# A change to a kernel

A Trainium2 kernel in raw Bass. Each change is traced through the code before it is run; then its result is given, and at the end why.

## The inputs

From the reference program:

~~~python
D_MODEL = 1024
BATCH = 1
SEQ = 128
DEPTH = 1
DEC_BATCH = 1
DEC_SEQ = 512
PAST_LEN = 128
GRID_W = 64
EPS = 1e-6
POOL_WIDTH = 256
POOL_GROUPS = 4
POOL_WINDOWS = (2, 4, 8, 16)
HYENA_WIDTH = 256
HYENA_BANDS = 16
HYENA_EMB = 1 + 2 * HYENA_BANDS
HYENA_FFN = 64
SCONV_WIDTH = 256
NA_HEADS = 8
NA_HEAD_DIM = 64
NA_WIDTH = NA_HEADS * NA_HEAD_DIM
NA_ROWS = 8
NA_COLS = 16
QBLK_COLS = 16
KBLK_COLS = 32
CTX_QBLK = 128
N_BRANCH = 4
IN_WIDTH = POOL_WIDTH + 3 * HYENA_WIDTH + 3 * SCONV_WIDTH + 3 * NA_WIDTH
MOE_GROUPS = 4
MOE_EXPERTS_PER_GROUP = 8
MOE_TOP_K = 2
MOE_D_FF = 256
kernel_name = 'hybrid_dit_step'
~~~

The reference program's inputs, by name, type and shape:

~~~text
x_prompt: float32 [1, 128, 1024]
x_sample: float32 [1, 512, 1024]
cache_k: float32 [1, 1, 128, 8, 64]
cache_v: float32 [1, 1, 128, 8, 64]
c: float32 [1, 1024]
c_ctx: float32 [1024]
w_ada: float32 [1, 1024, 6144]
b_ada: float32 [1, 6144]
norm_mix: float32 [1, 1024]
w_in: float32 [1, 1024, 3328]
w_gate: float32 [1, 1024, 4096]
b_gate: float32 [1, 4096]
pool_w: float32 [1, 4, 64, 64]
pool_scale: float32 [1, 256]
hyena_conv: float32 [1, 3, 768]
hyena_f1: float32 [1, 33, 64]
hyena_fb1: float32 [1, 64]
hyena_f2: float32 [1, 64, 64]
hyena_fb2: float32 [1, 64]
hyena_f3: float32 [1, 64, 256]
hyena_freq: float32 [1, 64]
hyena_decay: float32 [1, 256]
hyena_bias: float32 [1, 256]
sconv_w: float32 [1, 3, 256]
na_rpb: float32 [1, 8, 15, 31]
w_br_a: float32 [1, 256, 1024]
w_br_b: float32 [1, 256, 1024]
w_br_c: float32 [1, 256, 1024]
w_br_d: float32 [1, 512, 1024]
w_out: float32 [1, 1024, 1024]
norm_ffn: float32 [1, 1024]
w_route_group: float32 [1, 1024, 4]
b_route_group: float32 [1, 4]
w_route_exp: float32 [1, 4, 1024, 8]
b_route_exp: float32 [1, 4, 8]
w_e_gate: float32 [1, 4, 8, 1024, 256]
w_e_up: float32 [1, 4, 8, 1024, 256]
w_e_down: float32 [1, 4, 8, 256, 1024]
norm_final: float32 [1024]
~~~

## The kernel

This version passes the check below. Parts that the changes do not touch are left out, as marked.

~~~python
from contextlib import ExitStack
import numpy as np
import concourse.bass as bass
from concourse import mybir
F32 = mybir.dt.float32
U32 = mybir.dt.uint32
I32 = mybir.dt.int32
ALU = mybir.AluOpType
ACT = mybir.ActivationFunctionType
AX = mybir.AxisListType
P = 128
D = 1024
KD = D // P
TC, TL = 128, 512
T = TC + TL
NT = T // P
GRID_W = 64
HEADS, HD = 8, 64
NG, NE, FF = 4, 8, 256
EXPERTS = NG * NE
EPS = 1e-6
SCALE = HD ** -0.5
NEG = -1e30
PAD = 8
CPAD = PAD
LPAD = PAD + TC + PAD
WPAD = LPAD + TL + PAD
NBL, NBC = 3 * TL // 4, 3 * TC // 4
RPB_R, RPB_C = 15, 31
BROWS = 14
RPB_PAD = 64
CAP = 100
BLOCKS = -(-T // CAP)
LIST = BLOCKS * CAP
NPAIR = 2 * T
NOV = 16
W0 = 384
CW_ = 256
CHUNKS = [256, 512, 768, 1024, 1280, 1536, 0, 1792, 2048, 2304, 2560, 2816, 3072]
V_CHUNKS = (11, 12)
CHUNK_OF = {at // P + i: c for c, at in enumerate(CHUNKS) if c < 11 for i in range(2)}
SLOT = {t: n % 8 for n, t in enumerate([2, 3, 4, 5, 6, 7, 8, 9, 10, 11, 12, 13, 0, 1])}
BRANCHES = [(0, 0, 2), (2, 2, 2), (1, 1, 2), (3, 3, 4)]
def layout(items):
    at, out = 0, {}
    for name, n in items:
        out[name] = (at, at + n)
        at += n
    out["_"] = (0, at)
    return out
CB = layout([("ident", P), ("ones", P), ("before", P), ("window", GRID_W), ("negdist", NT), ("gid", NG),
             ("eid", NE), ("slot0", EXPERTS), ("pair", 2 * NT), ("invwin", 2), ("edge", 2 * 4 * PAD),
             ("eps", 1), ("thr", BLOCKS - 1), ("blk", 2 * (BLOCKS - 1)), ("iota", NOV), ("nopair", 1)])
CV = layout([("b_ada", 48), ("norm_mix", 8), ("b_gate", 32), ("norm_ffn", 8), ("pool_scale", 2),
             ("hyena_bias", 2), ("hyena_conv", 18), ("sconv_w", 6)])
CW = layout([("c", 16), ("fb1", 1), ("fb2", 1), ("freq", 1)])
def constants():
    f = np.float32
    blob = np.zeros((P, CB["_"][1]), f)
    def put(name, v):
        blob[:v.shape[0], CB[name][0]:CB[name][1]] = v
# ... lines 62 to 70 left out
    put("gid", np.tile(np.arange(NG) - 64.0, (P, 1)))
    put("eid", np.tile(np.arange(NE) - 64.0, (P, 1)))
    put("slot0", np.tile(np.arange(EXPERTS) * float(LIST), (P, 1)))
# ... lines 74 to 85 left out
    put("thr", np.tile(CAP * (np.arange(BLOCKS - 1) + 1.0), (P, 1)))
    e, b = i[:32, None], np.arange(BLOCKS - 1)[None, :] + 1
    put("blk", np.stack([e + 0 * b, e * LIST + b * CAP], 2).reshape(32, -1))
    put("iota", np.tile(np.arange(NOV), (P, 1)))
    put("nopair", np.full((P, 1), 2.0 * NPAIR))
    def odd_dft(L):
        n = 3 * L // 2
        a = 2 * np.pi * ((2 * np.arange(n // 2)[None, :] + 1) * np.arange(n)[:, None] % (2 * n)) / (2 * n)
        fwd = np.concatenate([np.cos(a[:L]), -np.sin(a[:L])], 1)
        b = a[L // 2:L // 2 + L].T * 1.0
        inv = np.concatenate([np.cos(b), -np.sin(b)], 0) * (2.0 / n)
        return fwd.astype(f), inv.astype(f)
# ... lines 98 to 104 left out
    def embed(L):
        t = np.arange(L, dtype=f)
        w = f(2.0 * np.pi / L) * t
        bands = np.linspace(1e-4, 15, 16, dtype=f)
        a = (w[:, None] * bands).astype(f)
        return np.concatenate([(t / f(L - 1))[:, None], np.cos(a), -np.sin(a)], 1).T
    z = np.concatenate([embed(TC), embed(TL)], 1).astype(f)
    lists = np.full((EXPERTS, LIST), 2.0 * NPAIR, f)
    return {"blob": blob, "dft": dft, "z": z, "lists": lists}
def make_steps():
    s = [("vec", 1), ("ada", 0), ("f1",), ("ada", 1), ("f2",), ("vec", 0), ("adaT", 0), ("ada", 2), ("f3", 0), ("f3", 1),
         ("adaT", 1), ("ada", 3), ("nrm",), ("adaT", 2), ("adaT", 3)]
    s += [("xT", t) for t in range(NT)]
    s += [("p", t) for t in (2, 3, 4, 5, 6, 7, 8, 9, 10, 11)] + [("uT", 0), ("uT", 1)]
    s += [("p", t) for t in (12, 13, 0, 1)] + [("dft", k) for k in range(4)]
    s += [("p", t) for t in range(14, 22)] + [("pw", 0), ("pw", 1), ("idft", 0), ("idft", 1)]
    s += [("v", t) for t in range(NT)] + [("krow",), ("ckT",)]
    n = 0
    for b in range(len(BRANCHES)):
        for dj in range(KD):
            att = n < 4 * NT
            if att:
                s += [("S", 2 * n), ("S", 2 * n + 1)]
            if 0 < n <= 4 * NT:
                s += [("OT", n - 1)]
            s += [("gate", b, dj)]
            if att:
                s += [("PT", 2 * n), ("PT", 2 * n + 1)]
            s += [("br", b, dj)]
            if att:
                s += [("O", n)]
            if n % 3 == 2 and n < 18:
                s += [("ada", 4 + n // 3)]
            if n % 3 == 0 and 0 < n <= 18:
                s += [("adaT", 3 + n // 3)]
            n += 1
        if b == 2:
            s += [("rows",)]
    for t in range(NT):
        s += [("out", t)]
        if t >= 1:
            s += [("hT", t - 1)]
        if t >= 2:
            s += [("route", t - 2)]
    s += [("hT", NT - 1), ("route", NT - 2), ("route", NT - 1)]
    s += [("ada", 10), ("pos",), ("count",), ("further",), ("lists",), ("ada", 11), ("turn",), ("adaT", 10),
          ("adaT", 11), ("rows2",)]
    return s
STEPS = make_steps()
AT = {s: n for n, s in enumerate(STEPS)}
assert len(AT) == len(STEPS)
def loads_of(step):
    k = step[0]
    if k == "ada":
        return [("ada", step[1], h) for h in range(2)]
    if k == "p":
        return [("win", CHUNK_OF[step[1]])]
    if k == "v":
        return [("win", c) for c in V_CHUNKS]
    if k == "gate":
        return [("gate", step[1], step[2] // 2)]
    if k == "br":
        return [("branch", step[1], i) for i in range(BRANCHES[step[1]][2] // 2)]
    if k == "out":
        return [("wout", i) for i in range(KD // 2)]
    return []
RING, HELD = 4, 2
SLOTF = 2048
LAST = {}
# ... lines 174 to 176 left out
LOADS = list(LAST.items())
PLACE, _used = {}, [[] for _ in range(RING + HELD)]
# ... lines 179 to 182 left out
    PLACE[_name] = (_slot, len(_used[_slot]) + 1, _used[_slot][-1] if _used[_slot] else None)
    _used[_slot].append(_last)
def job(m):
    n = m // 2
    return 2 * (n // NT) + m % 2, n % NT
def build(nc, I, O):
    with ExitStack() as ctx:
        def sb(name, n, parts=P, dt=F32):
            return ctx.enter_context(nc.sbuf_tensor(name, [parts, n], dt))
        def sem(name):
            return ctx.enter_context(nc.semaphore(name))
# ... lines 194 to 196 left out
        ada = sb("ada", 48 * 2)
        mod = sb("mod", 8 * KD)
        scT = sb("scT", 16)
# ... lines 200 to 204 left out
        RA = sb("hT_region", KD * T)
        RR = sb("ring_region", (RING + HELD) * SLOTF)
        RY = sb("mixer_region", 6 * T)
        RQ = sb("qkv_region", 12 * T)
        RP = sb("padded_region", 8 * WPAD)
        RD = sb("dft_region", 8 * NBL + 2 * NBC + 6 * TL + 2 * TC)
        RB = sb("bias_region", 2 * BROWS * GRID_W)
        RH = sb("hyena_region", 8800)
        def c_(name, parts=P):
            return cb[0:parts, CB[name][0]:CB[name][1]]
        def v_(name):
            return colv[:, CV[name][0]:CV[name][1]]
        ident = c_("ident")
        hT = RA[:, :].rearrange("p (k t) -> p k t", k=KD)
        ring = [RR[:, SLOTF * s:SLOTF * (s + 1)] for s in range(RING + HELD)]
# ... lines 220 to 232 left out
        decay = RQ[:, NT * D + T + 640:NT * D + T + 896]
        pt = RP[:, :].rearrange("p (s t) -> p s t", s=8)
        fl_n = 4 * 2 * NBL
        adr = [[RD[0:2, 512 * i:512 * (i + 1)] for i in range(2)],
               [RD[0:2, KD * T + 512 * i:KD * T + 512 * (i + 1)] for i in range(2)],
               [RQ[0:2, 512 * i:512 * (i + 1)] for i in range(2)]]
        def ada_row(c):
            return adr[0 if c < 4 else 1 if c < 10 else 2][c % 2]
        FLt = RD[:, 0:fl_n].rearrange("p (k f) -> p k f", k=4)
        FC = RD[:, fl_n:fl_n + 2 * NBC]
        il = fl_n + 2 * NBC
        IL = RD[:, il:il + 6 * TL].rearrange("p (k t) -> p k t", k=6)
        IC = RD[:, il + 6 * TL:il + 6 * TL + 2 * TC].rearrange("p (k t) -> p k t", k=2)
        merged = RD[:, 0:KD * T].rearrange("p (k t) -> p k t", k=KD)
        UF = RH[:, 0:2560].rearrange("p (t c) -> p t c", t=NT)
# ... lines 248 to 263 left out
        gate = RP[:, 4 * T:6 * T].rearrange("p (i t) -> p i t", i=2)
# ... lines 265 to 267 left out
        rowb = RH[:, 0:8 * D].rearrange("p (i d) -> p i d", i=8)
        h2row = RY[:, 0:2 * D].rearrange("p (i d) -> p i d", i=2)
        junk = RY[:, 2 * D:3 * D]
        g2rows = RQ[0:16, 2 * D:2 * D + P]
        pwb = ctx.enter_context(nc.sbuf_tensor("pool_w_blocks", [P, 2, P], F32))
        wA = small[:, 0:5]
        wB = small[:, 5:10]
# ... lines 275 to 278 left out
        def take(n):
            nonlocal b0
            b0 += n
            return RP[:, b0 - n:b0]
# ... lines 283 to 300 left out
        pair_ps = [ctx.enter_context(nc.psum_tensor(f"pair{i}", [P, 1024], F32)) for i in range(4)]
        rows_d = nc.dram_tensor("mod_rows", [64, P], F32, kind="Internal").ap()
        hid_d = nc.dram_tensor("h2_pairs", [NPAIR, D], F32, kind="Internal").ap()
        out_d = nc.dram_tensor("moe_pairs", [NPAIR, D], F32, kind="Internal").ap()
        rpb_d = nc.dram_tensor("rpb_by_column", [HEADS * RPB_R, GRID_W, GRID_W], F32, kind="Internal").ap()
        list_d = nc.dram_tensor("slot_lists", [EXPERTS * LIST, 1], F32, kind="Internal").ap()
# ... lines 307 to 311 left out
                             "pw_in", "route_in", "nfin_in"))
        rows_out, rows_in, list_init, list_out, idx_in = (
            sem(n) for n in ("rows_out", "rows_in", "list_init", "list_out", "idx_in"))
        rpb_out, cond_in, g2_out, g2_in = sem("rpb_out"), sem("cond_in"), sem("g2_out"), sem("g2_in")
        h2_out = [sem(f"h2_out{i}") for i in range(2)]
        x_again, kv_out, y_out = sem("x_again"), sem("kv_out"), sem("y_out")
        dve_own, act_own, pool_own = sem("dve_own"), sem("act_own"), sem("pool_own")
        (vec_done, scT_done, ssq_done, rms_done, xn_done, mod1_done, sin_in, sin_out, env_done, filt_done,
         abs_done, conv_done, u_done, hs_done, ysp_done, ya_pooled, yb_done, yc_done, padded_read, bias_ready01,
         bias_ready, exp_in, exp_out, merged_add, orow_done, mod_done, x1_done, ssq2_done, rms2_done,
         h2a_done, h2_done, gexp_in, gexp_out, mask_done, slots_done, flags_done, sel_done, list_ready) = (
            sem(n) for n in ("vec_done", "scT_done", "ssq_done", "rms_done", "xn_done", "mod1_done", "sin_in",
# ... lines 324 to 327 left out
                             "mask_done", "slots_done", "flags_done", "sel_done", "list_ready"))
        def ps(step):
            return pair_ps[AT[step] % 4]
        def computed(eng, step):
            eng.wait_ge(psum_full[AT[step] % 4], AT[step] // 4 + 1)
        def drained(eng, step):
            eng.wait_ge(psum_free[AT[step] % 4], AT[step] // 4 + 1)
        def frees(ins, step):
            ins.then_inc(psum_free[AT[step] % 4], 1)
        def loaded(eng, name):
            slot, nth, _ = PLACE[name]
            eng.wait_ge(ring_full[slot], 16 * nth)
            return ring[slot]
        class Own:
            def __init__(self, eng, s):
                self.eng, self.s, self.n = eng, s, 0
            def put(self, ins):
                self.n += 1
                ins.then_inc(self.s, 1)
            def wait(self):
                self.eng.wait_ge(self.s, self.n)
            def link(self, ins):
                self.put(ins)
                self.wait()
        wsets = [(RA[:, 0:2048], RA[:, 2048:4096], RD[:, 0:2048]),
                 (RD[:, 2048:4096], RD[:, 4096:6144], RH[:, 6144:8192]),
                 (RR[:, 0:2048], RR[:, 2048:4096], RR[:, 4096:6144]),
                 (RR[:, 6144:8192], RR[:, 8192:10240], RR[:, 10240:12288])]
        wsets = [(a.rearrange("p (k f) -> p k f", k=KD), b.rearrange("p (k f) -> p k f", k=KD),
                  c.rearrange("p (k n) -> p k n", k=2)) for a, b, c in wsets]
        SETS = len(wsets)
        BUFS = 4
# ... lines 360 to 365 left out
        w_full = [sem(f"expert_weights{i}") for i in range(SETS)]
        xg_full = [sem(f"gathered{i}") for i in range(BUFS)]
# ... lines 368 to 374 left out
        MX, MG, MD = pair_ps[0], pair_ps[1], pair_ps[2]
# ... lines 376 to 380 left out
        def n_further(eng):
            eng.wait_ge(list_ready, 1)
            return eng.value_load(ovi[0:1, 2 * NOV:2 * NOV + 1].bitcast(I32), min_val=0, max_val=NOV)
        @block.sync
        def _(sp):
            w_in, w_gate, w_out, w_ada = I["w_in"][0], I["w_gate"][0], I["w_out"][0], I["w_ada"][0]
            sp.dma_start(cb[:, :], I["blob"]).then_inc(blob_in, 16)
            for name, _ in LOADS:
# ... lines 389 to 408 left out
                if name == ("ada", 1, 1):
                    sp.dma_start(xrow[:, 0, :], I["x_prompt"][0]).then_inc(x_in, 16)
                    sp.dma_start(xrow[:, 1:NT, :], I["x_sample"][0].rearrange("(t p) d -> p t d", p=P)
                                 ).then_inc(x_in, 16)
                if name == ("branch", 3, 1):
                    computed(sp, ("O", 4 * NT - 1))
                    sp.wait_ge(kv_out, 32)
                    sp.dma_start(x1[:, 0, :], I["x_prompt"][0]).then_inc(x_again, 16)
                    sp.dma_start(x1[:, 1:NT, :], I["x_sample"][0].rearrange("(t p) d -> p t d", p=P)
                                 ).then_inc(x_again, 16)
            wg = I["w_e_gate"].rearrange("l g e (p k) f -> (l g e) p k f", p=P)
            wu = I["w_e_up"].rearrange("l g e (p k) f -> (l g e) p k f", p=P)
            wd = I["w_e_down"].rearrange("l g e (k p) n -> (l g e) p k n", p=P)
            def load_expert(e, s, done):
                for dst, src in zip(wsets[s], (wg, wu, wd)):
                    sp.dma_start(dst, src[e] if isinstance(e, int) else
                                 src[bass.ds(e, 1)].rearrange("a p k n -> (a p) k n")).then_inc(done, 16)
            computed(sp, ("route", NT - 1))
            load_expert(0, 0, w_full[0])
            sp.wait_ge(h2_done, NT)
            load_expert(1, 1, w_full[1])
            computed(sp, ("ada", 11))
            sp.wait_ge(xg_full[0], 16)
            load_expert(2, 2, w_full[2])
            load_expert(3, 3, w_full[3])
            with sp.Fori(1, EXPERTS // SETS) as i:
                for s in range(SETS):
                    sp.wait_ge(dn_full, i * SETS + (s + 1 - SETS))
                    load_expert(i * SETS + s, s, w_full[s])
            n = n_further(sp)
            sp.wait_ge(dn_full, EXPERTS)
            with sp.If(n > 0):
                with sp.Fori(0, n) as i:
                    sp.wait_ge(dn_full, EXPERTS + i)
                    e = sp.value_load(ovi[0:1, bass.ds(i, 1)].bitcast(I32), min_val=0, max_val=EXPERTS - 1)
                    load_expert(e, 0, ov_w)
            sp.wait_ge(scatters_done, 1)
            for t in range(NT):
                for s in range(2):
# ... lines 448 to 456 left out
        def _(pool):
# ... lines 458 to 486 left out
            def load_bias(h, done):
                for half in range(2):
                    at = h * RPB_R + 1 - half
                    src = rpb_d[at:at + BROWS].rearrange("r q c -> q r c")
                    pool.dma_start(bias[h][64 * half:64 * half + 64, :].rearrange("p (s c) -> p s c", s=BROWS),
                                   src).then_inc(done, 16)
            def mask_bias(h):
                w = c_("window").unsqueeze(1).to_broadcast([P, BROWS, GRID_W])
                b = bias[h].rearrange("p (s c) -> p s c", s=BROWS)
                return pool.tensor_tensor(b, b, w, ALU.add)
# ... lines 497 to 515 left out
            def mod_rows():
                computed(pool, ("O", 4 * NT - 1))
                drained(pool, ("rows",))
                pool.dma_start(rows_d[16:64, :], junk[0:48, 0:P]).then_inc(rows_out, 16)
                pool.wait_ge(rows_out, 16)
                rv = rows_d.rearrange("(i k) c -> i (k c)", k=KD)
                for i in range(2, 8):
                    pool.dma_start(rowb[:, i, :], rv[i].partition_broadcast(P)).then_inc(rows_in, 16)
            def router_weights():
                pool.dma_start(wroute[:, :, 0:NG], I["w_route_group"][0].rearrange("(k p) n -> p k n", p=P)
                               ).then_inc(route_in, 16)
                for g in range(NG):
                    pool.dma_start(wroute[:, :, NG + NE * g:NG + NE * (g + 1)],
                                   I["w_route_exp"][0, g].rearrange("(k p) n -> p k n", p=P)).then_inc(route_in, 16)
                pool.dma_start(rbias[:, 0:NG], I["b_route_group"][0].partition_broadcast(P)).then_inc(route_in, 16)
                pool.dma_start(rbias[:, NG:36], I["b_route_exp"][0].rearrange("g e -> (g e)").partition_broadcast(P)
                               ).then_inc(route_in, 16)
# ... lines 533 to 539 left out
            for t in range(NT):
                k = 0 if t == 0 else 1
                pool.wait_ge(h2a_done, t + 1)
                if t == 0:
                    pool.wait_ge(rows_in, 96)
                pool.tensor_tensor(h2row[:, t % 2, :], h2row[:, t % 2, :], rowb[:, 6 + k, :], ALU.add
                                   ).then_inc(h2_done, 1)
                pool.wait_ge(h2_done, t + 1)
                for s in range(2):
                    pool.dma_start(hid_d[s * T + t * P:s * T + (t + 1) * P, :], h2row[:, t % 2, :]
                                   ).then_inc(h2_out[t % 2], 16)
            pool.dma_start(fin_n, I["norm_final"].partition_broadcast(P)).then_inc(nfin_in, 16)
            for t in range(NT):
                computed(pool, ("hT", t))
# ... lines 554 to 557 left out
            for n in range(2 * NT):
                pool.indirect_dma_start(list_d, bass.IndirectOffsetOnAxis(ap=slotu[:, n:n + 1].bitcast(U32), axis=0),
                                        c_("pair")[:, n:n + 1], None).then_inc(list_out, 16)
            pool.wait_ge(list_out, 32 * NT)
            pool.dma_start(idxrow[0:EXPERTS, 0:CAP],
                           list_d.rearrange("(e t) a -> e (t a)", e=EXPERTS)[:, 0:CAP]).then_inc(idx_in, 16)
            def gather(e, b, idx_ap):
                pool.indirect_dma_start(xg[b], None, hid_d, bass.IndirectOffsetOnAxis(ap=idx_ap, axis=0),
                                        bounds_check=NPAIR - 1, oob_is_err=False).then_inc(xg_full[b], 16)
            def scatter(b, idx_ap):
                pool.indirect_dma_start(out_d, bass.IndirectOffsetOnAxis(ap=idx_ap, axis=0), yg[b], None,
                                        bounds_check=NPAIR - 1, oob_is_err=False).then_inc(y_sent[b], 16)
# ... lines 570 to 572 left out
            pool.wait_ge(h2_out[1], 32 * 2)
            pool.wait_ge(pool_own, own.n)
            for e in range(BUFS):
                gather(e, e, idxu[0:CAP, e:e + 1])
            def block_of(e, u):
                if e + BUFS <= EXPERTS:
                    pool.wait_ge(xT_full, e + 1)
                    gather(e + BUFS, u, idxu[0:CAP, e + BUFS:e + BUFS + 1])
                pool.wait_ge(dn_free, e + 1)
                scatter(u, idxu[0:CAP, e:e + 1])
            drained(pool, ("rows2",))
            pool.dma_start(rows_d[0:16, :], g2rows).then_inc(g2_out, 16)
            pool.wait_ge(g2_out, 16)
            for i in range(2):
                pool.dma_start(rowb[:, i, :],
                               rows_d[KD * i:KD * (i + 1), :].rearrange("k c -> (k c)").partition_broadcast(P)
                               ).then_inc(g2_in, 16)
            for e in range(EXPERTS):
                block_of(e, e % BUFS)
            def step_over():
                pool.sem_inc(pool_steps, 1)
            n = n_further(pool)
            for u in range(BUFS):
                pool.wait_ge(y_sent[u], 16 * EXPERTS // BUFS)
            pool.wait_ge(xg_full[0], 16 * (EXPERTS // BUFS + 1))
            with pool.If(n > 0):
                with pool.Fori(0, n) as i:
                    at = pool.value_load(ovi[0:1, bass.ds(i + NOV, 1)].bitcast(I32), min_val=0,
                                         max_val=EXPERTS * LIST - CAP)
                    pool.dma_start(idxo[0:CAP, 0:1], list_d[bass.ds(at, CAP), :]).then_inc(ov_idx_in, 16)
                    pool.wait_ge(ov_idx_ready, i + 1)
                    step_over()
# ... lines 605 to 607 left out
                    scatter(0, idxo[0:CAP, 1:2].bitcast(U32))
                    pool.wait_ge(y_sent[0], i * 16 + (16 * EXPERTS // BUFS + 16))
            pool.sem_inc(scatters_done, 1)
            pool.wait_ge(g2_in, 32)
            for t in range(NT):
                a = fin_d[t][:, 0, :]
                pool.wait_ge(fin_sum, t + 1)
                pool.tensor_tensor(a, a, rowb[:, min(t, 1), :], ALU.mult).then_inc(fin_g2, 1)
        @block.scalar
        def _(act):
            own = Own(act, act_own)
            act.wait_ge(pool_own, 1)
            act.dma_start(vrows[1][0:8, :], I["c_ctx"].rearrange("(r c) -> r c", c=P)).then_inc(cond_in, 16)
            act.dma_start(vrows[1][8:16, :], I["c"][0].rearrange("(r c) -> r c", c=P)).then_inc(cond_in, 16)
            for n, name in enumerate(("hyena_fb1", "hyena_fb2", "hyena_freq")):
                act.dma_start(vrows[1][16 + n:17 + n, 0:64], I[name]).then_inc(cond_in, 16)
            def squares():
                act.wait_ge(x_in, 32)
                for t in range(NT):
                    own.put(act.activation(RA[:, D * t:D * (t + 1)], xrow[:, t, :], ACT.Square,
                                           accum_out=ssq[:, t:t + 1]))
                own.wait()
                act.activation(rms, ssq, ACT.Sqrt, bias=c_("eps"), scale=1.0 / D).then_inc(rms_done, 1)
            def vec(i):
                st = ("vec", i)
                computed(act, st)
                n = (CV if i == 0 else CW)["_"][1]
                frees(act.activation((colv if i == 0 else colw)[:, 0:n], ps(st)[:, 0:n], ACT.Copy), st)
                if i == 1:
                    drained(act, st)
                    act.activation(scT[:, :], colw[:, 0:16], ACT.Silu).then_inc(scT_done, 1)
# ... lines 639 to 652 left out
            for st in STEPS:
                k = st[0]
                if k == "vec":
                    vec(st[1])
                elif k == "ada":
                    c = st[1]
                    computed(act, st)
                    if c in (4, 5):
                        computed(act, ("idft", 1))
                    frees(act.activation(ada_row(c), ps(st)[0:2, 0:512], ACT.Copy), st)
                    if c == 2:
                        squares()
# ... lines 665 to 749 left out
            def turned(e, u, first=False):
                act.wait_ge(xT_full, e + 1)
                if not first:
                    act.wait_ge(gu_full, e - 1)
                act.activation(xgT[u % 2][:, :, 0:CAP], MX[:, :].rearrange("p (k b) -> p k b", k=KD)[:, :, 0:CAP],
                               ACT.Copy).then_inc(xT_free, 1)
            def silu(e, u, first=False):
                act.wait_ge(gu_full, e + 1)
                if not first:
                    act.wait_ge(gu_free, e - 1)
                act.activation(sil[u % 2][:, :, 0:CAP],
                               MG[:, 0:512].rearrange("p (f b) -> p f b", f=4)[:, 0:2, 0:CAP], ACT.Silu
                               ).then_inc(sil_done, 1)
# ... lines 763 to 788 left out
        def _(dve):
# ... lines 790 to 793 left out
            def normalise():
                dve.wait_ge(rms_done, 1)
                link(dve.reciprocal(rstd, rms))
                for t in range(NT):
                    ts(xrow[:, t, :], xrow[:, t, :], rstd[:, t:t + 1], None, ALU.mult).then_inc(xn_done, 1)
            def conv3(dst, src, w):
                n = WPAD - 2 * PAD
                link(ts(dst[:, PAD:PAD + n], src[:, PAD - 1:PAD - 1 + n], w[0], None, ALU.mult))
                link(stt(dst[:, PAD:PAD + n], src[:, PAD:PAD + n], w[1], dst[:, PAD:PAD + n], ALU.mult, ALU.add))
                return stt(dst[:, PAD:PAD + n], src[:, PAD + 1:PAD + 1 + n], w[2], dst[:, PAD:PAD + n], ALU.mult,
                           ALU.add)
            def both(ap):
                return (ap[:, CPAD:CPAD + TC], ap[:, LPAD:LPAD + TL])
# ... lines 807 to 826 left out
                def taps(r):
                    return [w[:, 6 * k + r:6 * k + r + 1] for k in range(3)]
# ... lines 829 to 837 left out
            def short_conv(c):
                for t in (8 + c, 10 + c, 12 + c):
                    drained(dve, ("p", t))
                xc, bg, cg = (pt[:, SLOT[t + c], :] for t in (8, 10, 12))
                w = v_("sconv_w")
                link(tt(xc, xc, cg, ALU.mult))
                link(conv3(cg, xc, [w[:, 2 * k + c:2 * k + c + 1] for k in range(3)]))
                for s, d in enumerate((yT[:, 4 + c, 0:TC], yT[:, 4 + c, TC:T])):
                    tt(d, both(bg)[s], both(cg)[s], ALU.mult).then_inc(yc_done, 1)
            def pool_mixer(j):
                drained(dve, ("p", j))
                u = pt[:, SLOT[j], :]
                A, B = cvt[:, 0, :], cvt[:, 1, :]
# ... lines 851 to 888 left out
            def hyena_out(c):
                st = ("idft", c)
                computed(dve, st)
                outs = (yT[:, 2 + c, 0:TC], yT[:, 2 + c, TC:T])
                put(ts(outs[0], ps(st)[:, W0:W0 + TC], nrm[:, 2 * c:2 * c + 1], None, ALU.mult))
                frees(ts(outs[1], ps(st)[:, W0 + TC:1024], nrm[:, 2 * c + 1:2 * c + 2], None, ALU.mult), st)
                drained(dve, st)
                for s in range(2):
                    put(stt(outs[s], both(uc[:, c, :])[s], v_("hyena_bias")[:, c:c + 1], outs[s], ALU.mult, ALU.add))
                own.wait()
                put(tt(outs[0], outs[0], both(x0[:, c, :])[0], ALU.mult))
                tt(outs[1], outs[1], both(x0[:, c, :])[1], ALU.mult).then_inc(yb_done, 1)
# ... lines 901 to 924 left out
            def attention_out(n):
                st = ("O", n)
                computed(dve, st)
                dve.wait_ge(exp_out, 2 * n + 2)
                if n:
                    drained(dve, ("O", n - 1))
                link(dve.reciprocal(rsum, expsum))
                if n >= 1:
                    computed(dve, ("OT", n - 1))
                put(ts(orow[:, 0:HD], ps(st)[:, 0:HD], rsum[:, 0:1], None, ALU.mult))
                frees(ts(orow[:, HD:P], ps(st)[:, HD:P], rsum[:, 1:2], None, ALU.mult), st)
            def merge(b, dj):
                st = ("br", b, dj)
                n = b * KD + dj
                computed(dve, st)
                drained(dve, ("gate", b, dj))
                if b == 0:
                    if n == 0:
                        computed(dve, ("idft", 1))
                    frees(tt(merged[:, dj, :], ps(st)[:, W0:1024], gate[:, n % 2, :], ALU.mult), st)
                    return
                if n > KD:
                    dve.wait_ge(merged_add, n - KD)
                frees(tt(gtmp, ps(st)[:, W0:1024], gate[:, n % 2, :], ALU.mult), st)
            def ada_columns(c):
                st = ("adaT", c)
                computed(dve, st)
                b = v_("b_ada")[:, 4 * c:4 * c + 4].unsqueeze(2).to_broadcast([P, 4, 2])
                if c == 0:
                    drained(dve, ("vec", 0))
                frees(tt(ada[:, 8 * c:8 * c + 8].rearrange("p (m k) -> p m k", k=2),
                         ps(st)[:, 0:8].rearrange("p (m k) -> p m k", k=2), b, ALU.add), st)
            def col(part, k):
                return ada[:, 16 * part:16 * part + 16].rearrange("p (m k) -> p k m", k=2)[:, k, :]
            for st in STEPS:
# ... lines 960 to 962 left out
                elif k == "f3":
# ... lines 964 to 970 left out
                    f = UF[:, ts_:ts_ + n, 256:512]
                    stt(env[:, ts_:ts_ + n, :], f, -1.0, f, ALU.mult, ALU.max).then_inc(abs_done, 1)
                elif k == "nrm":
                    computed(dve, st)
                    frees(dve.reciprocal(nrm, ps(st)[:, 0:4]), st)
                elif k == "adaT":
                    if st[1] == 2:
                        normalise()
                    ada_columns(st[1])
                    if st[1] == 3:
                        drained(dve, st)
                        for kind in range(2):
                            stt(a1[:, kind, :], col(1, kind), 1.0, v_("norm_mix"), ALU.add, ALU.mult
                                ).then_inc(mod1_done, 1)
                elif k == "xT":
                    t = st[1]
                    kind = 0 if t == 0 else 1
                    dve.wait_ge(mod1_done, 2)
# ... lines 989 to 1009 left out
                elif k == "O":
                    attention_out(st[1])
                elif k == "br":
                    merge(st[1], st[2])
                elif k == "rows":
                    mv = mod[:, :].rearrange("p (i m) -> p i m", m=KD)
                    drained(dve, ("adaT", 9))
                    for kind in range(2):
                        put(dve.tensor_copy(mv[:, 2 + kind, :], col(2, kind)))
                        put(stt(mv[:, 4 + kind, :], col(4, kind), 1.0, v_("norm_ffn"), ALU.add, ALU.mult))
                        dve.tensor_copy(mv[:, 6 + kind, :], col(3, kind)).then_inc(mod_done, 1)
                    computed(dve, st)
                    frees(dve.tensor_copy(junk[0:48, 0:P], ps(st)[0:48, 0:P]), st)
                elif k == "rows2":
                    mv = mod[:, :].rearrange("p (i m) -> p i m", m=KD)
                    drained(dve, ("adaT", 11))
                    put(dve.tensor_copy(mv[:, 0, :], col(5, 0)))
                    dve.tensor_copy(mv[:, 1, :], col(5, 1)).then_inc(mod_done, 1)
                    computed(dve, st)
                    frees(dve.tensor_copy(g2rows, ps(st)[0:16, 0:P]), st)
                elif k == "out":
                    t = st[1]
                    kind = 0 if t == 0 else 1
                    computed(dve, st)
                    if t == 0:
                        dve.wait_ge(rows_in, 96)
                        dve.wait_ge(x_again, 32)
                        dve.wait_ge(rows_out, 16)
                    tmp = h2row[:, t % 2, :]
                    if t >= 2:
# ... lines 1040 to 1058 left out
                    def first_max(vals, top, n, ids, scratch, out):
                        link(dve.tensor_reduce(top, vals, AX.X, ALU.max))
                        link(tt(out, vals, top.unsqueeze(2).to_broadcast([P, NT, n]), ALU.is_equal))
                        idb = ids.unsqueeze(1).to_broadcast([P, NT, n])
                        link(tt(scratch, out, idb, ALU.mult))
                        link(dve.tensor_reduce(r5[11], scratch, AX.X, ALU.min))
                        link(tt(out, r5[11].unsqueeze(2).to_broadcast([P, NT, n]), idb, ALU.is_equal))
# ... lines 1066 to 1128 left out
            def hidden(e, u, first=False):
                dve.wait_ge(sil_done, e + 1)
                if not first:
                    dve.wait_ge(dn_full, e - 1)
                tt(hid[u % 2][:, :, 0:CAP], MG[:, 512:1024].rearrange("p (f b) -> p f b", f=4)[:, 0:2, 0:CAP],
                   sil[u % 2][:, :, 0:CAP], ALU.mult).then_inc(gu_free, 1)
            def result(e, u, i, first=False):
                dve.wait_ge(dn_full, e + 1)
                if not first:
                    dve.wait_ge(y_sent[u], i * 16)
                dve.tensor_copy(yg[u], MD[0:CAP, :]).then_inc(dn_free, 1)
# ... lines 1140 to 1179 left out
        def _(pe):
            mm = pe.matmul
            def wide(ps_, lhsT, rhs, start, stop, m=P):
                mm(ps_[0:m, W0:W0 + TC], lhsT, rhs[:, 0:TC], start=start, stop=stop)
                return mm(ps_[0:m, W0 + TC:1024], lhsT, rhs[:, TC:T], start=start, stop=stop)
            def turn(out, in_, n=P):
                return pe.transpose(out, in_, ident[0:n, 0:n])
            def attention_s(m):
                h, t = job(m)
                a, j = HD * (h % 2), h // 2
                q = qT[a:a + HD, j, P * t:P * (t + 1)]
                keys = kT[a:a + HD, j, 0:TC] if t == 0 else ckT[a:a + HD, j, :]
                ins = mm(p_[:, W0:W0 + TC], q, keys, start=True, stop=True)
                if t:
                    ins = mm(p_[:, W0 + TC:1024], q, kT[a:a + HD, j, TC:T], start=True, stop=True)
                return ins
            for n, st in enumerate(STEPS):
# ... lines 1197 to 1221 left out
                            for t in tl:
                                ins = mm(p_[:, 2 * c + kind:2 * c + kind + 1], env[:, t, P * c:P * (c + 1)],
                                         c_("ones")[:, 0:1], start=(t == tl[0]), stop=(t == tl[-1]))
                elif k == "ada":
                    if st[1] == 0:
                        pe.wait_ge(scT_done, 1)
                    sc = scT[:, :].rearrange("p (c k) -> p k c", c=2)
# ... lines 1229 to 1241 left out
                        ins = turn(p_[:, P * kt:P * (kt + 1)], xrow[:, t, P * kt:P * (kt + 1)])
                elif k == "p":
                    t = st[1]
                    w = loaded(pe, loads_of(st)[0]).rearrange("p (k n) -> p k n", k=KD)
                    at = P * t - CHUNKS[CHUNK_OF[t]]
                    if t == 2:
                        for t_ in range(NT):
# ... lines 1249 to 1326 left out
                    ins = turn(p_[:, 0:P], orow)
                elif k == "gate":
                    b, dj = st[1:]
                    w = loaded(pe, loads_of(st)[0]).rearrange("p (k n) -> p k n", k=KD)
                    at = P * (dj % 2)
                    for kt in range(KD):
                        ins = wide(p_, w[:, kt, at:at + P], hT[:, kt, :], kt == 0, kt == KD - 1)
# ... lines 1334 to 1348 left out
                        src = (yaT, ycT, ybT, qT)[b][:, min(i, 1) if b < 3 else i, :]
                        ins = wide(p_, w[:, i % 2, P * dj:P * (dj + 1)], src, i == 0, i == kb - 1)
                elif k == "rows":
                    pe.wait_ge(mod_done, 2)
                    ins = turn(p_[0:48, 0:P], mod[:, 16:64])
                elif k == "rows2":
                    pe.wait_ge(mod_done, 3)
                    ins = turn(p_[0:16, 0:P], mod[:, 0:16])
                elif k == "out":
                    t = st[1]
                    if t == 0:
# ... lines 1360 to 1406 left out
            def turn_x(e, u, arrivals):
                pe.wait_ge(xg_full[u], arrivals)
                if not isinstance(e, int) or e:
                    pe.wait_ge(xT_free, e)
                for kt in range(KD):
                    ins = turn(MX[:, P * kt:P * kt + CAP], xg[u].rearrange("r (p k) -> r k p", k=KD)[:, kt, :], CAP)
                ins.then_inc(xT_full, 1)
            def up(e, u, s, arrived, weights, turned):
                pe.wait_ge(arrived, weights)
                pe.wait_ge(xT_free, turned)
                if not isinstance(e, int) or e:
                    pe.wait_ge(gu_free, e)
                for g, w in enumerate(wsets[s][0:2]):
                    for f in range(2):
                        for kt in range(KD):
                            ins = mm(MG[:, 512 * g + P * f:512 * g + P * f + CAP], w[:, kt, P * f:P * (f + 1)],
                                     xgT[u][:, kt, 0:CAP], start=(kt == 0), stop=(kt == KD - 1))
                ins.then_inc(gu_full, 1)
            def down(e, u, s):
                pe.wait_ge(gu_free, e + 1)
                if not isinstance(e, int) or e:
                    pe.wait_ge(dn_free, e)
                for half in range(2):
                    for f in range(2):
                        ins = mm(MD[0:CAP, 512 * half:512 * (half + 1)], hid[u][:, f, 0:CAP],
                                 wsets[s][2][:, f, 512 * half:512 * (half + 1)], start=(f == 0), stop=(f == 1))
                ins.then_inc(dn_full, 1)
# ... lines 1434 to 1453 left out
_INS = ["x_prompt", "x_sample", "cache_k", "cache_v", "c", "c_ctx", "w_ada", "b_ada", "norm_mix", "w_in", "w_gate",
# ... lines 1455 to 1458 left out
_OUTS = [(1, TC, D), (1, TL, D), (1, 1, TC, HEADS, HD), (1, 1, TC, HEADS, HD)]
def kernel(**inputs):
# ... lines 1461 to 1470 left out
    for name, a in given.items():
        arrays[f"in_{name}"] = a
        aps[name] = nc.dram_tensor(f"in_{name}", a.shape, _mybir.dt.from_np(a.dtype), kind="ExternalInput").ap()
    outs = [nc.dram_tensor(f"out_{i}", shape, F32, kind="ExternalOutput").ap() for i, shape in enumerate(_OUTS)]
# ... lines 1475 to 1478 left out
~~~

## The check

Each version is built for the chip and then run in the instruction-level simulator with its race detector on. The run must end, and the outputs must be finite and agree with the reference within bounds. A version can fail by a data race, a semaphore race, a deadlock, NaN or inf, wrong values, a read of memory that it has not written, or a refusal by the build. The simulator fills memory that was never written with NaN and refuses most reads of bytes that still belong to an earlier tile. The race detector takes semaphore waits and drains, with what follows from them, as order. Queue order serves between TensorE's matmuls and transposes, except in the row-tile case below; on another engine it does not order a compute instruction's write after an earlier compute instruction's read, whatever the distance. It also counts as data races, when nothing orders them, two engines on one PSUM bank and 32-partition quadrant, reads included; two matmuls from different row tiles of one tiling mode into one bank and quadrant; and two Pool instructions in which different Q7 cores both read or both write the same 16 partitions, the cores being counted from each operand's start partition. A wait on an engine's compute instruction covers its earlier compute instructions. Most reads of SBUF or PSUM bytes last written under another tensor's name are refused, padding included.

## Change 1, to the kernel above

~~~diff
--- before.py
+++ after.py
@@ -133,10 +133,8 @@
             s += [("br", b, dj)]
             if att:
                 s += [("O", n)]
-            if n % 3 == 2 and n < 18:
+            if n % 3 == 2 and n < 3 * KD:
                 s += [("ada", 4 + n // 3)]
-            if n % 3 == 0 and 0 < n <= 18:
-                s += [("adaT", 3 + n // 3)]
             n += 1
         if b == 2:
             s += [("rows",)]
@@ -147,8 +145,7 @@
         if t >= 2:
             s += [("route", t - 2)]
     s += [("hT", NT - 1), ("route", NT - 2), ("route", NT - 1)]
-    s += [("ada", 10), ("pos",), ("count",), ("further",), ("lists",), ("ada", 11), ("turn",), ("adaT", 10),
-          ("adaT", 11), ("rows2",)]
+    s += [("pos",), ("count",), ("further",), ("lists",), ("turn",)]
     return s
 STEPS = make_steps()
 AT = {s: n for n, s in enumerate(STEPS)}
@@ -162,7 +159,9 @@
     if k == "v":
         return [("win", c) for c in V_CHUNKS]
     if k == "gate":
-        return [("gate", step[1], step[2] // 2)]
+        n = step[1] * KD + step[2]
+        early = [("ada", 4 + n // 3, h) for h in range(2)] if n % 3 == 0 and n < 3 * KD else []
+        return early + [("gate", step[1], step[2] // 2)]
     if k == "br":
         return [("branch", step[1], i) for i in range(BRANCHES[step[1]][2] // 2)]
     if k == "out":
@@ -233,11 +232,10 @@
         decay = RQ[:, NT * D + T + 640:NT * D + T + 896]
         pt = RP[:, :].rearrange("p (s t) -> p s t", s=8)
         fl_n = 4 * 2 * NBL
-        adr = [[RD[0:2, 512 * i:512 * (i + 1)] for i in range(2)],
-               [RD[0:2, KD * T + 512 * i:KD * T + 512 * (i + 1)] for i in range(2)],
-               [RQ[0:2, 512 * i:512 * (i + 1)] for i in range(2)]]
+        adr = [RD[0:2, 512 * i:512 * (i + 1)] for i in range(2)]
         def ada_row(c):
-            return adr[0 if c < 4 else 1 if c < 10 else 2][c % 2]
+            return adr[c % 2]
+        apart = RH[:, 8192:8704].rearrange("p (h n) -> p h n", h=2)
         FLt = RD[:, 0:fl_n].rearrange("p (k f) -> p k f", k=4)
         FC = RD[:, fl_n:fl_n + 2 * NBC]
         il = fl_n + 2 * NBC
@@ -268,7 +266,6 @@
         rowb = RH[:, 0:8 * D].rearrange("p (i d) -> p i d", i=8)
         h2row = RY[:, 0:2 * D].rearrange("p (i d) -> p i d", i=2)
         junk = RY[:, 2 * D:3 * D]
-        g2rows = RQ[0:16, 2 * D:2 * D + P]
         pwb = ctx.enter_context(nc.sbuf_tensor("pool_w_blocks", [P, 2, P], F32))
         wA = small[:, 0:5]
         wB = small[:, 5:10]
@@ -312,7 +309,7 @@
                              "pw_in", "route_in", "nfin_in"))
         rows_out, rows_in, list_init, list_out, idx_in = (
             sem(n) for n in ("rows_out", "rows_in", "list_init", "list_out", "idx_in"))
-        rpb_out, cond_in, g2_out, g2_in = sem("rpb_out"), sem("cond_in"), sem("g2_out"), sem("g2_in")
+        rpb_out, cond_in, ada_summed = sem("rpb_out"), sem("cond_in"), sem("modulation_summed")
         h2_out = [sem(f"h2_out{i}") for i in range(2)]
         x_again, kv_out, y_out = sem("x_again"), sem("kv_out"), sem("y_out")
         dve_own, act_own, pool_own = sem("dve_own"), sem("act_own"), sem("pool_own")
@@ -349,10 +346,10 @@
             def link(self, ins):
                 self.put(ins)
                 self.wait()
-        wsets = [(RA[:, 0:2048], RA[:, 2048:4096], RD[:, 0:2048]),
-                 (RD[:, 2048:4096], RD[:, 4096:6144], RH[:, 6144:8192]),
-                 (RR[:, 0:2048], RR[:, 2048:4096], RR[:, 4096:6144]),
-                 (RR[:, 6144:8192], RR[:, 8192:10240], RR[:, 10240:12288])]
+        wsets = [(RR[:, 0:2048], RR[:, 2048:4096], RR[:, 4096:6144]),
+                 (RR[:, 6144:8192], RR[:, 8192:10240], RR[:, 10240:12288]),
+                 (RA[:, 0:2048], RA[:, 2048:4096], RD[:, 0:2048]),
+                 (RD[:, 2048:4096], RD[:, 4096:6144], RH[:, 6144:8192])]
         wsets = [(a.rearrange("p (k f) -> p k f", k=KD), b.rearrange("p (k f) -> p k f", k=KD),
                   c.rearrange("p (k n) -> p k n", k=2)) for a, b, c in wsets]
         SETS = len(wsets)
@@ -423,13 +420,12 @@
                 for dst, src in zip(wsets[s], (wg, wu, wd)):
                     sp.dma_start(dst, src[e] if isinstance(e, int) else
                                  src[bass.ds(e, 1)].rearrange("a p k n -> (a p) k n")).then_inc(done, 16)
+            computed(sp, ("out", NT - 1))
+            load_expert(0, 0, w_full[0])
+            load_expert(1, 1, w_full[1])
             computed(sp, ("route", NT - 1))
-            load_expert(0, 0, w_full[0])
+            load_expert(2, 2, w_full[2])
             sp.wait_ge(h2_done, NT)
-            load_expert(1, 1, w_full[1])
-            computed(sp, ("ada", 11))
-            sp.wait_ge(xg_full[0], 16)
-            load_expert(2, 2, w_full[2])
             load_expert(3, 3, w_full[3])
             with sp.Fori(1, EXPERTS // SETS) as i:
                 for s in range(SETS):
@@ -516,10 +512,10 @@
             def mod_rows():
                 computed(pool, ("O", 4 * NT - 1))
                 drained(pool, ("rows",))
-                pool.dma_start(rows_d[16:64, :], junk[0:48, 0:P]).then_inc(rows_out, 16)
+                pool.dma_start(rows_d, junk[0:64, 0:P]).then_inc(rows_out, 16)
                 pool.wait_ge(rows_out, 16)
                 rv = rows_d.rearrange("(i k) c -> i (k c)", k=KD)
-                for i in range(2, 8):
+                for i in range(8):
                     pool.dma_start(rowb[:, i, :], rv[i].partition_broadcast(P)).then_inc(rows_in, 16)
             def router_weights():
                 pool.dma_start(wroute[:, :, 0:NG], I["w_route_group"][0].rearrange("(k p) n -> p k n", p=P)
@@ -541,7 +537,7 @@
                 k = 0 if t == 0 else 1
                 pool.wait_ge(h2a_done, t + 1)
                 if t == 0:
-                    pool.wait_ge(rows_in, 96)
+                    pool.wait_ge(rows_in, 128)
                 pool.tensor_tensor(h2row[:, t % 2, :], h2row[:, t % 2, :], rowb[:, 6 + k, :], ALU.add
                                    ).then_inc(h2_done, 1)
                 pool.wait_ge(h2_done, t + 1)
@@ -580,13 +576,6 @@
                     gather(e + BUFS, u, idxu[0:CAP, e + BUFS:e + BUFS + 1])
                 pool.wait_ge(dn_free, e + 1)
                 scatter(u, idxu[0:CAP, e:e + 1])
-            drained(pool, ("rows2",))
-            pool.dma_start(rows_d[0:16, :], g2rows).then_inc(g2_out, 16)
-            pool.wait_ge(g2_out, 16)
-            for i in range(2):
-                pool.dma_start(rowb[:, i, :],
-                               rows_d[KD * i:KD * (i + 1), :].rearrange("k c -> (k c)").partition_broadcast(P)
-                               ).then_inc(g2_in, 16)
             for e in range(EXPERTS):
                 block_of(e, e % BUFS)
             def step_over():
@@ -608,7 +597,6 @@
                     scatter(0, idxo[0:CAP, 1:2].bitcast(U32))
                     pool.wait_ge(y_sent[0], i * 16 + (16 * EXPERTS // BUFS + 16))
             pool.sem_inc(scatters_done, 1)
-            pool.wait_ge(g2_in, 32)
             for t in range(NT):
                 a = fin_d[t][:, 0, :]
                 pool.wait_ge(fin_sum, t + 1)
@@ -654,11 +642,9 @@
                 k = st[0]
                 if k == "vec":
                     vec(st[1])
-                elif k == "ada":
+                elif k == "ada" and st[1] < 4:
                     c = st[1]
                     computed(act, st)
-                    if c in (4, 5):
-                        computed(act, ("idft", 1))
                     frees(act.activation(ada_row(c), ps(st)[0:2, 0:512], ACT.Copy), st)
                     if c == 2:
                         squares()
@@ -946,8 +932,30 @@
                 if n > KD:
                     dve.wait_ge(merged_add, n - KD)
                 frees(tt(gtmp, ps(st)[:, W0:1024], gate[:, n % 2, :], ALU.mult), st)
-            def ada_columns(c):
-                st = ("adaT", c)
+            def sum_third(c, part):
+                sc = scT[:, :].rearrange("p (c k) -> p c k", c=2)
+                work = [(h, kt, kind) for h in range(2) for kt in range(KD) for kind in range(2)]
+                each = -(-len(work) // 3)
+                own.wait()
+                for h, kt, kind in work[each * part:each * (part + 1)]:
+                    w = ring[PLACE["ada", c, h][0]].rearrange("p (k n) -> p k n", k=KD)
+                    if kt + kind == 0:
+                        loaded(dve, ("ada", c, h))
+                        computed(dve, PLACE["ada", c, h][2])
+                        if c > 4:
+                            computed(dve, ("ada", c - 1))
+                    acc = w[:, 0, :] if kind else apart[:, h, :]
+                    if kt == 0:
+                        own.wait()
+                        put(ts(acc, w[:, 0, :], sc[:, kind, 0:1], None, ALU.mult))
+                    else:
+                        dve.wait_ge(dve_own, own.n - (kt > 1))
+                        put(stt(acc, w[:, kt, :], sc[:, kind, kt:kt + 1], acc, ALU.mult, ALU.add))
+                if part == 2:
+                    own.wait()
+                    dve.sem_inc(ada_summed, 1)
+            def ada_columns(st):
+                c = st[1]
                 computed(dve, st)
                 b = v_("b_ada")[:, 4 * c:4 * c + 4].unsqueeze(2).to_broadcast([P, 4, 2])
                 if c == 0:
@@ -976,12 +984,14 @@
                 elif k == "adaT":
                     if st[1] == 2:
                         normalise()
-                    ada_columns(st[1])
+                    ada_columns(st)
                     if st[1] == 3:
                         drained(dve, st)
                         for kind in range(2):
                             stt(a1[:, kind, :], col(1, kind), 1.0, v_("norm_mix"), ALU.add, ALU.mult
                                 ).then_inc(mod1_done, 1)
+                elif k == "ada" and st[1] >= 4:
+                    ada_columns(st)
                 elif k == "xT":
                     t = st[1]
                     kind = 0 if t == 0 else 1
@@ -1010,29 +1020,28 @@
                 elif k == "O":
                     attention_out(st[1])
                 elif k == "br":
+                    n = st[1] * KD + st[2]
+                    if n < 3 * KD:
+                        sum_third(4 + n // 3, n % 3)
                     merge(st[1], st[2])
                 elif k == "rows":
                     mv = mod[:, :].rearrange("p (i m) -> p i m", m=KD)
-                    drained(dve, ("adaT", 9))
+                    drained(dve, ("ada", 11))
                     for kind in range(2):
+                        put(dve.tensor_copy(mv[:, kind, :], col(5, kind)))
                         put(dve.tensor_copy(mv[:, 2 + kind, :], col(2, kind)))
                         put(stt(mv[:, 4 + kind, :], col(4, kind), 1.0, v_("norm_ffn"), ALU.add, ALU.mult))
-                        dve.tensor_copy(mv[:, 6 + kind, :], col(3, kind)).then_inc(mod_done, 1)
+                        put(dve.tensor_copy(mv[:, 6 + kind, :], col(3, kind)))
+                    own.wait()
+                    dve.sem_inc(mod_done, 1)
                     computed(dve, st)
-                    frees(dve.tensor_copy(junk[0:48, 0:P], ps(st)[0:48, 0:P]), st)
-                elif k == "rows2":
-                    mv = mod[:, :].rearrange("p (i m) -> p i m", m=KD)
-                    drained(dve, ("adaT", 11))
-                    put(dve.tensor_copy(mv[:, 0, :], col(5, 0)))
-                    dve.tensor_copy(mv[:, 1, :], col(5, 1)).then_inc(mod_done, 1)
-                    computed(dve, st)
-                    frees(dve.tensor_copy(g2rows, ps(st)[0:16, 0:P]), st)
+                    frees(dve.tensor_copy(junk[0:64, 0:P], ps(st)[0:64, 0:P]), st)
                 elif k == "out":
                     t = st[1]
                     kind = 0 if t == 0 else 1
                     computed(dve, st)
                     if t == 0:
-                        dve.wait_ge(rows_in, 96)
+                        dve.wait_ge(rows_in, 128)
                         dve.wait_ge(x_again, 32)
                         dve.wait_ge(rows_out, 16)
                     tmp = h2row[:, t % 2, :]
@@ -1222,6 +1231,15 @@
                             for t in tl:
                                 ins = mm(p_[:, 2 * c + kind:2 * c + kind + 1], env[:, t, P * c:P * (c + 1)],
                                          c_("ones")[:, 0:1], start=(t == tl[0]), stop=(t == tl[-1]))
+                elif k == "ada" and st[1] >= 4:
+                    pe.wait_ge(ada_summed, st[1] - 3)
+                    for h, name in enumerate([("ada", st[1], h) for h in range(2)]):
+                        sums = [apart[:, h, :], loaded(pe, name)[:, 0:CW_]]
+                        for m in range(CW_ // P):
+                            for kind in range(2):
+                                at = 2 * (CW_ // P * h + m) + kind
+                                ins = mm(p_[:, at:at + 1], sums[kind][:, P * m:P * (m + 1)], c_("ones")[:, 0:1],
+                                         start=True, stop=True)
                 elif k == "ada":
                     if st[1] == 0:
                         pe.wait_ge(scT_done, 1)
@@ -1242,7 +1260,7 @@
                         ins = turn(p_[:, P * kt:P * (kt + 1)], xrow[:, t, P * kt:P * (kt + 1)])
                 elif k == "p":
                     t = st[1]
-                    w = loaded(pe, loads_of(st)[0]).rearrange("p (k n) -> p k n", k=KD)
+                    w = loaded(pe, loads_of(st)[-1]).rearrange("p (k n) -> p k n", k=KD)
                     at = P * t - CHUNKS[CHUNK_OF[t]]
                     if t == 2:
                         for t_ in range(NT):
@@ -1327,7 +1345,7 @@
                     ins = turn(p_[:, 0:P], orow)
                 elif k == "gate":
                     b, dj = st[1:]
-                    w = loaded(pe, loads_of(st)[0]).rearrange("p (k n) -> p k n", k=KD)
+                    w = loaded(pe, loads_of(st)[-1]).rearrange("p (k n) -> p k n", k=KD)
                     at = P * (dj % 2)
                     for kt in range(KD):
                         ins = wide(p_, w[:, kt, at:at + P], hT[:, kt, :], kt == 0, kt == KD - 1)
@@ -1349,11 +1367,8 @@
                         src = (yaT, ycT, ybT, qT)[b][:, min(i, 1) if b < 3 else i, :]
                         ins = wide(p_, w[:, i % 2, P * dj:P * (dj + 1)], src, i == 0, i == kb - 1)
                 elif k == "rows":
-                    pe.wait_ge(mod_done, 2)
-                    ins = turn(p_[0:48, 0:P], mod[:, 16:64])
-                elif k == "rows2":
-                    pe.wait_ge(mod_done, 3)
-                    ins = turn(p_[0:16, 0:P], mod[:, 0:16])
+                    pe.wait_ge(mod_done, 1)
+                    ins = turn(p_[0:64, 0:P], mod[:, 0:64])
                 elif k == "out":
                     t = st[1]
                     if t == 0:
~~~

### Trace

1. The hunks, in order.
   - Step list: `("ada", 4..11)` sit at n = 2, 5, ..., 23; `adaT` 4 to 11 and `rows2` go.
   - `loads_of(gate)`: ada halves are loaded from n%3 == 0.
   - `adr` shrinks to RD; `apart` = RH 8192:8704 is new; `g2rows` goes.
   - Semaphores: `g2_out` and `g2_in` go, `ada_summed` comes.
   - `wsets`: RR now holds sets 0 and 1, RA/RD/RH sets 2 and 3. SP waits change.
   - Pool: 64 rows and eight broadcasts, `rows_in` 128, no second round trip.
   - ACT: ada below 4 only.
   - DVE: `sum_third`, `ada_columns(st)`, `rows` for 64 rows.
   - PE: column sums by ones; `loads_of(st)[-1]`; `rows` of 64.

2. Schedule. n runs 0 to 31. c = 4 + n//3 gives 4 at n=2, 7 at n=11, 11 at n=23. `("rows",)` follows n=23, after `("ada", 11)`. Each `ada` step takes one PSUM pair, is filled by PE and freed once by `ada_columns(st)`. ACT skips these through `st[1] < 4`, so it frees nothing twice. `drained(dve, ("ada", 11))` names a step that exists.

3. Can the loader and PE block each other? The slot rule (lines 179 to 182) is partly left out. At any gate the live ring loads are at most two ada halves and one gate weight, three of four ring slots. In rotation over six n's the loads are a, a', g(n 0-1), g(n 2-3), a, a', g(n 4-5). The a needed at n=3 replaces the a that dies at the `ada` step of n=2; the gate weight of n=4 replaces the one of n=0-1; the a of n=6 replaces g(n 2-3). Each predecessor is dead before the new first use, so a rotation has no cycle. `ada` at n=2 waits `ada_summed` >= 1, which DVE raises at `br` n=2, earlier in both programs. For c=11 it waits 8; the eighth increment comes at n=23. No wait points forward.

4. `loaded(dve, ...)` and reuse of a slot. The DMA's full 16 is awaited on `ring_full[slot]`, and the Trainium skill (DMA page) says only the full count means that all data landed. The slot's last user is `("ada", c)`. PE reaches it after `ada_summed`, which follows `own.wait()`, so DVE's reads and its write into `w[:, 0, :]` are complete before SP refills the slot. `PLACE[...][2]` must be a step; many earlier win loads have occupied the ring, though the assignment itself is unseen.

5. `sum_third` by hand. `work` has 32 items and `each` is 11: items 0-10, 11-21, 22-31. h=1 starts at item 16, in part 1, where `kt + kind == 0` waits for that half. Item 0 writes `apart[:, 0]` from `w[:,0]`; item 1 overwrites `w[:,0]`. Does the overwrite race the read? `if kt == 0: own.wait()` closes it. Items 2 and 3 (kt=1) wait for the full `own.n`. From kt=2, `own.n - 1` covers the same kind's previous operation, two back, with only the other kind's still in flight, on another accumulator. The Vector page of the Trainium skill warns that same-engine read-after-write is unsafe without a semaphore; here each has one.

6. Do part boundaries disturb that count? `merge` and `attention_out` put on the same semaphore between parts, but each part opens with `own.wait()`. The second item of part 1 and of part 2 waits for `own.n - 1`, which still includes everything before the part. Part 2 ends with `own.wait()`, then `dve.sem_inc(ada_summed, 1)`, so the increment follows completion and not mere dispatch.

7. Reuse of `apart`. For c=5 at n=3, the first write waits `computed(dve, ("ada", 4))`, PE's read. `scT` is written by ACT: DVE has no direct wait on `scT_done`, but it has waited on later PE steps, and PE waited `scT_done` at ada 0. That order follows transitively. Previous use of RH 8192:8704 is in left-out layout lines (248 to 263); `rowb` ends at 8192 and set 3 at 8192, so no printed user overlaps it.

8. Values. `sc` here is `"p (c k) -> p c k"`, so `sc[:, kind, kt:kt+1]` is a [128,1] scalar for condition `kind`. PE sums partitions by `c_("ones")[:, 0:1]` into column 2*(2h+m)+kind, 0 to 7, matching `ps(st)[:, 0:8]` read as (m k). Each matmul has start and stop. By the PSUM page `first_mm` clears bits, not data, so the earlier columns survive. Row 0 and column 0 tiling throughout: no row-tile clash.

9. `rows`. Eight `put` instructions fill mod 0:64 (kinds 0,1 at i = 0..7), then `own.wait()` and `mod_done` 1; PE waits 1 and turns [128,64] into [64,128]. `junk[0:64]` is RY columns 2048:2176, in the mixer region. Is yT still read there? The b=2 branch at n=23 precedes `rows` on PE, and DVE writes after `computed(dve, st)`. Closed. b=3 reads qT.

10. Pool. `rows_d` is [64,128] and is written in full, then awaited at 16 before the broadcasts. Rows 0 and 1 now land early in RH 0:2048; the wait `drained(pool, ("rows",))` comes after all attention steps. The final multiply used to wait `g2_in`; Pool already waited `rows_in` 128 at t=0 of the h2 loop, so those rows are present. DVE waits 128 also. Who else might use RH 0:2048 during routing is not printed.

11. Expert sets. 6 * 2048 = 12288 columns, exactly RR. Sets 0 and 1 load after `computed(sp, ("out", NT - 1))`, the last PE use of ring weights; all ada reads were at n<=23. Set 2 (RA, RD 0:2048) waits for the last `route`, after `hT` reads. Set 3 includes RH 6144:8192, rowb 6 and 7, and waits `h2_done` NT, when Pool's last read is complete. Is the lost `xg_full[0]` wait needed? No printed tenant of RR lives through routing: the ring held ada 10 and 11 there before, and those loads are gone. The loop waits `dn_full` i*4+s-3 as each set is reused; the overflow waits for all 32 before reusing set 0.

12. Names. No printed line still uses `rows2`, `g2_in`, `g2rows`, `adaT` above 3 or three-way `adr`. `own.n - (kt > 1)` is an integer; `[-1]` picks the gate weight after the early loads, and a `p` step has one load only.

13. Weighing. No fault follows from the printed lines. The riskiest new access is DVE's in-place sum in a ring slot; `own.wait()` before `ada_summed`, with PE's wait on it and the loader's wait on `("ada", c)`, closes it. What remains is the unseen tenancy of RH 8192:8704, RH 0:2048 and RR. The forecast is a pass.

Verdict before the run: it passes the check (chance of passing: 73 in 100).

### Result

The version passed the check.

## Why change 1 passed

A near version failed with a data race:

~~~text
RaceCondition: Single-core race (core 0)
WRITE(ring_region) without proper synchronization with prior op READ(ring_region) which is PE instruction #641, but this WRITE is only synchronized with PE instructions through #639.
Prior Instruction I-4057 :  PE Matmult out=[dt.float32@pair1_set+512:[[1024, 128], [1, 512]]] in=[dt.float32@hT_region_set+128:[[5120, 128], [1, 512]], dt.float32@ring_region_set+2048:[[12288, 128], [1, 128]]] start_tensor_calc=True stop_tensor_calc=False tile_size=(128, 128) tile_position=(0, 0) 
[cut]
~~~

From that version to this one:

~~~diff
--- before.py
+++ after.py
@@ -942,4 +942,5 @@
                     if kt + kind == 0:
                         loaded(dve, ("ada", c, h))
+                        computed(dve, PLACE["ada", c, h][2])
                         if c > 4:
                             computed(dve, ("ada", c - 1))
@@ -1260,5 +1261,5 @@
                 elif k == "p":
                     t = st[1]
-                    w = loaded(pe, loads_of(st)[0]).rearrange("p (k n) -> p k n", k=KD)
+                    w = loaded(pe, loads_of(st)[-1]).rearrange("p (k n) -> p k n", k=KD)
                     at = P * t - CHUNKS[CHUNK_OF[t]]
                     if t == 2:
@@ -1345,5 +1346,5 @@
                 elif k == "gate":
                     b, dj = st[1:]
-                    w = loaded(pe, loads_of(st)[0]).rearrange("p (k n) -> p k n", k=KD)
+                    w = loaded(pe, loads_of(st)[-1]).rearrange("p (k n) -> p k n", k=KD)
                     at = P * (dj % 2)
                     for kt in range(KD):
~~~

The easiest place to break is the ring, where DVE now overwrites row block 0 of an ada slot: `acc = w[:, 0, :] if kind else apart[:, h, :]`. That is sound only if PE does not read the slot as gate weights. At n % 3 == 0 and n < 24, `loads_of` a gate returns `early + [("gate", ...)]`, so the gate weight is the last entry, and `loads_of(st)[-1]` selects it.

The near version took `[0]`, the first ada half. Its message names a PE read of `ring_region` at 2048 with 128 columns, moving `hT_region` from 128, output at pair1 + 512, start set. That is the second `wide` matmul of kt = 0 at an even dj. Counting `STEPS`, the gate of n = 0 has index 61, pair 1; n = 12 has 161, also pair 1. Both load ada early. The `p` steps on pair 1 all have at = 128, so they do not fit. Most likely it is n = 0.

`sum_third` runs before `merge`, whose `drained(dve, ("gate", b, dj))` therefore comes too late to order the write. The message gives the rule: DVE was ordered only through #639, not #641. The repair also adds `computed(dve, PLACE["ada", c, h][2])`, but that names the step of the slot's earlier tenant, which ends before the ada half is loaded and so before a gate that reads this half; it could not order this write. The `[-1]` in the `p` branch changes nothing, because a `p` step has one load. By the code, `[0]` would also multiply by ada weights; that value result was not run.

On a chip. No chip run of this version is shown, and a pass in the simulator leaves that open.

The trace in hindsight. The forecast was right. Steps 5 and 12 decided it: the in-place sum, and `[-1]` picking the gate weight after the early loads. Step 12 gave that index one clause, and step 13 named other lines as what closes the ring access.

Step 6 is false in "`merge` and `attention_out` put on the same semaphore": `merge` only calls `frees`, which increments `psum_free`; of the two, only `attention_out` puts.

Step 3's claims on which load replaces which, and step 4's on earlier tenants, rested on the left-out `PLACE` lines. The pass settles, in the simulator, the doubts on RH 8192:8704, RH 0:2048 and RR.

To carry over. When a step's load list gains entries in front, check every index into that list: a stale `[0]` can make one engine read a buffer that another now overwrites.
